# A change to a kernel

A Trainium2 kernel in raw Bass. Each change is traced through the code before it is run; then its result is given, and at the end why.

## The inputs

From the reference program:

~~~python
D_MODEL = 1024
BATCH = 1
SEQ = 256
DEPTH = 2
HEAD_DIM = 64
BLOCK = 128
LRU_WIDTH = D_MODEL // 2
LRU_BLOCKS = 8
LRU_BLOCK = LRU_WIDTH // LRU_BLOCKS
CONV_WIDTH = 4
LRU_C = 8.0
FOX_HEADS = (D_MODEL // 2) // HEAD_DIM
DIL_HEADS = (D_MODEL // 2) // HEAD_DIM
DIL_PATTERN = ((128, 1), (512, 4), (2048, 16))
SWA_Q_HEADS = (D_MODEL // 2) // HEAD_DIM
SWA_KV_HEADS = 2
SWA_WINDOW = 128
MEM_LEN = 256
XA_HEADS = 4
XA_HEAD_DIM = D_MODEL // XA_HEADS
D_FF = 4 * D_MODEL
ROPE_THETA = 10000.0
EPS = 1e-6
N_EVEN = (DEPTH + 1) // 2
N_ODD = DEPTH // 2
FOX_W = FOX_HEADS * HEAD_DIM
DIL_W = DIL_HEADS * HEAD_DIM
SWA_QW = SWA_Q_HEADS * HEAD_DIM
SWA_KW = SWA_KV_HEADS * HEAD_DIM
AB_IN = 2 * LRU_WIDTH + 3 * FOX_W + FOX_HEADS
AB_MIX = LRU_WIDTH + FOX_W
CD_IN = 3 * DIL_W + SWA_QW + 2 * SWA_KW
CD_MIX = DIL_W + SWA_QW
DEPTH_2 = 1
GRID_W = 64
N_Q_HEADS = 8
N_KV_HEADS = 2
ATTN_WIDTH = N_Q_HEADS * HEAD_DIM
KV_WIDTH = N_KV_HEADS * HEAD_DIM
Q_BLOCK = 128
DN_HEADS = 8
def setup_inputs(seed=0):
    out = dict(first_inputs(seed))
    for name, value in second_inputs(seed + 1).items():
        if name != "x":
            out[name + "_2"] = value
    return out
def setup_inputs(seed=0):
    import zlib
    import numpy as np
    out = dict(_drawn_inputs(seed))
    spreads = {}
    factors = {'lru_b_a': 8.0,
     'lru_b_i': 3.425,
     'cd_sink': 8.0,
     'xa_norm': 3.073,
     'b_ada_2': 5.005,
     'norm1_w_2': 3.358,
     'q_norm_w_2': 8.0,
     'k_norm_w_2': 8.0,
     'dn_norm_w_2': 7.719,
     'norm2_w_2': 3.332}
    for name, (base, spread) in spreads.items():
        noise = np.random.default_rng([zlib.crc32(name.encode()), seed]).standard_normal(out[name].shape)
        drawn = base * np.exp(spread * noise) if base else spread * noise
        out[name] = __import__('jax').numpy.asarray(drawn.astype(out[name].dtype))
    for name, factor in factors.items():
        out[name] = (out[name] * factor).astype(out[name].dtype)
    return out
~~~

## The kernel

This version passes the check below. Parts that the changes do not touch are left out, as marked.

~~~python
import math
from contextlib import ExitStack
import numpy as np
import concourse.bass as bass
from concourse import mybir
F32 = mybir.dt.float32
ALU = mybir.AluOpType
ACT = mybir.ActivationFunctionType
AX = mybir.AxisListType
P = 128
S = 256
D = 1024
DC = D // P
TT = S // P
# ... lines 15 to 38 left out
for _name, _n in (("ones", P), ("eps", 1), ("ident", P), ("rot2", P),
                  ("cum", 2 * P), ("cos2", S), ("sin2", S), ("neg", 2 * P), ("slot", CAP), ("ehd", DC * 16),
                  ("rot1", P), ("cos1", S), ("sin1", S), ("m_fox", 2 * S), ("m_dil", 2 * S), ("m_swa", 2 * S)):
# ... lines 42 to 44 left out
def constants():
# ... lines 46 to 63 left out
    put("rot1", rotation(64))
# ... lines 65 to 70 left out
    put("cos1", np.cos(ang))
    put("sin1", np.sin(ang))
# ... lines 73 to 93 left out
def dense_units(a):
# ... lines 95 to 98 left out
    def matrix(w, n=D, c0=0):
        for c in range(c0, c0 + n, 512):
            unit(w, 0, D, c, min(512, c0 + n - c))
    matrix(a["ab_w_in"], 2560)
    matrix(a["ab_w_out"])
    for layer in range(2):
        if layer:
# ... lines 106 to 113 stand in the diff
            if i in ADA_AFTER:
                ada_units[len(units)] = len(ada_units)
                unit(a["w_ada_2"], 0, D, 512 * (len(ada_units) - 1), 512)
        for c in range(0, D, 512):
            for r in range(0, FF, D):
                unit(a["mlp_w_down"][layer], r, D, c, 512)
    for c0 in (1280, 768, 0):
        unit(a["w_in_2"], 0, D, c0, 512)
    unit(a["w_kv_2"], 0, D, 0, 384)
    for c0 in (1792, 2304):
        unit(a["w_in_2"], 0, D, c0, 512)
    gates_at = len(units)
    unit(a["w_in_2"], 0, D, 2848, 512)
    unit(a["w_in_2"], 0, D, 3360, 512)
    for c0 in (3872, 4384):
        unit(a["w_in_2"], 0, D, c0, 512)
    unit(a["w_attn_up_2"], 0, 512, 0, D)
    unit(a["w_dn_up_2"], 0, 512, 0, D)
    matrix(a["w_o_2"])
    return units, ada_units, gates_at
def program(nc, a, out, plan):
    ctx = ExitStack()
    with ctx:
# ... lines 137 to 141 left out
        xTt, hTt, side = sb("xT", DC * S), sb("hT", DC * S), sb("side", 2080)
        cols, cons, small_w = sb("cols", NCOL), sb("cons", NCON), sb("small_w", 64 + 256 + 128)
        arena, lru_w_, rtp = sb("arena", 13104), sb("lru_w", 1024), sb("root_pairs", 1024)
        more, rt, rs, sml = sb("more", 1280), sb("root", S), sb("rstd", S), sb("sml", 760)
        pb = ctx.enter_context(nc.psum_tensor("pb", [P, 8, 512], F32))
        def view(t, at, *shape):
            v = t[:, at:at + math.prod(shape)]
            if len(shape) == 2:
                return v.rearrange("p (a b) -> p a b", a=shape[0])
            if len(shape) == 3:
                return v.rearrange("p (a b c) -> p a b c", a=shape[0], b=shape[1])
            return v
# ... lines 154 to 156 left out
        def con(name, *shape):
            return view(cons, CONS[name][0], *(shape or (CONS[name][1],)))
        ident, ones, eps = con("ident"), con("ones"), con("eps")
        cum, neg = con("cum", 2, P), con("neg", 2, P)
        ehd = con("ehd", DC, 16)
        LATE = CONS["rot1"][0]
        w_f, w_ba, w_rt = view(small_w, 0, DC, 8), view(small_w, 64, DC, 32), view(small_w, 320, DC, NE)
        xT, hT, memT = view(xTt, 0, DC, S), view(hTt, 0, DC, S), view(side, 0, DC, S)
        qT, kT, vt, yT = (view(arena, 2048 * i, *((2, 1024) if i == 2 else (DC, S))) for i in range(4))
        sm, pr, pT = view(arena, 8192, 2, 2, S), view(arena, 9216, 2, 2, S), view(arena, 10240, 2, 512)
        sq = view(arena, 8192, DC, S)
        mn = yT
        up, uc = view(side, 0, 4, 259), view(side, 1040, 4, S)
        gt = view(arena, 6144, 4, S)
        lru_w = view(lru_w_, 0, 8, P)
        l_r, l_i, l_a = view(side, 0, 4, S), view(arena, 8192, 4, S), view(arena, 9216, 4, S)
        l_g = view(lru_w_, 0, 4, S)
# ... lines 174 to 180 stand in the diff
        dz = view(arena, 6144, 4, S)
        tA, tB = view(arena, 7168, 4, S), view(arena, 8192, 4, S)
        cth, dzt = view(arena, 5120, 4, S), view(more, 0, 4, S)
        gq, gk, gv = view(side, 0, 4, S), view(arena, 3072, 2, S), view(arena, 3584, 2, P)
        ra2, rb2 = view(arena, 4096, 2, S), view(arena, 4608, 2, S)
        gaT, d_o = view(side, 1024, 4, S), view(side, 0, 4, S)
        ktok, vtok = view(arena, 9216, 2, 512), view(arena, 10240, 2, 512)
        sqk, gsq, gksq = view(arena, 7168, DC, S), view(lru_w_, 0, 4, S), view(rtp, 0, 2, S)
        s_A, s_L, s_R, s_tmp = arena[:, 7168:8192], arena[:, 8192:9216], arena[:, 11312:12336], arena[:, 3840:4096]
        s_RT = s_A
        Tc, T64 = view(arena, 12336, 16, NB), view(arena, 5120, 16, 2 * NB)
        Xc, X6c = view(rtp, 0, 16, NB), view(lru_w_, 0, 16, 2 * NB)
        d_qg, d_kg = view(cons, LATE, 8, P), view(cons, LATE + 1024, 8, P)
        d_kd, d_S = view(arena, 4096, 2, 8, HD), view(arena, 11312, 2, 8, HD)
        d_vf, d_vs, d_v2 = view(more, 0, 2, 8, HD), view(arena, 7168, 2, 8, HD), view(arena, 8192, 2, 8, HD)
        osq = view(arena, 8192, 4, S)
        dnT = view(arena, 3072, 4, S)
        h2t, xe = view(arena, 0, 2, 1024), view(arena, 2048, DC, 512)
        rw = [arena[0:NE, 6144 + S * i:6144 + S * (i + 1)] for i in range(4)]
        Ph, Pq = view(arena, 10240, 2, 512), view(side, 1024, 2, 2 * P)
        tg, hg = view(arena, 7168, 2, S), view(arena, 7680, 2, S)
        hgT, yq, PGq = view(arena, 8192, 2, 2, P), view(arena, 8704, 2, S), view(arena, 9216, 2, S)
        sat = [0]
        def small(*shape):
            v = view(sml, sat[0], *shape)
# ... lines 206 to 224 left out
        d_LT, d_AT, d_TT = (view(ring, i * UNIT, 2, 16, P) for i in (LSLOT, ASLOT, TSLOT))
# ... lines 226 to 235 left out
        for e in range(NE):
            for j in range(NU):
                units.append((a["w_experts"][NU * e + j], D, 512))
                slot_of.append(ESLOT[j])
        nth = [slot_of[:u + 1].count(slot_of[u]) for u in range(len(units))]
        sga, sgd = view(ring, GSLOT * UNIT, DC, S), view(ring, GSLOT * UNIT + DC * S, DC, S)
# ... lines 242 to 252 left out
        rot_ready = sem("rotated")
# ... lines 254 to 270 left out
        one_ready, tt_zero, t64_zero, solved = sem("identity"), sem("diagonals_zeroed"), sem("wide_zeroed"), sem("solved")
# ... lines 272 to 278 left out
        STAGES = [("fox", 8), ("xa0", 4), ("dil", 8), ("swa", 8), ("xa1", 4), ("gqa", 8)]
        HEADS = dict(STAGES)
        FIRST_HEAD = {}
        for _s, _h in STAGES:
# ... lines 283 to 288 stand in the diff
            return 8 * (h % 2) + 2 * (h // 2)
        def rows_of(g, n=NB):
            return slice(n * g, n * g + n)
        def copied(eng, *names):
            for name in names:
                b, _, use = fillings[name]
                eng.wait_ge(freed[b], use)
        def outs(stage):
            step = 1 if stage in WIDE else 2
            return [f"o{FIRST_HEAD[stage] + h}" for h in range(0, HEADS[stage], step)]
# ... lines 299 to 303 left out
        def _(pe):
            at, bank, norms, hs = [0], [0], [0], [0]
            def fill(name, b=None):
                if b is None:
# ... lines 308 to 314 left out
            def mark(ins, name, complete=True, u=None):
                b, _, use = fillings[name]
                marks[b] += 1
                ins.then_inc(filled[b], 1)
                if complete:
                    fillings[name] = (b, marks[b], use)
                if u is not None:
                    unit_read[u] = (b, marks[b])
            def take():
                while at[0] in ada_units:
                    at[0] += 1
                u = at[0]
                at[0] += 1
                pe.wait_ge(loaded[slot_of[u]], 16 * nth[u])
                return slot_ap(u), u
            def mm(o, l, r, st, sp):
                return nc.tensor.matmul(o, l, r, start=st, stop=sp)
# ... lines 332 to 335 left out
            def columns(tag, rhs, kc=DC, ready=None):
                w, u = take()
                nt = w.shape[2] // P
                for b in range(0, nt, 2):
                    ps = fill(f"{tag}{b // 2}")
                    for j in range(2):
                        for k in range(kc):
                            if ready is not None and b == 0 and j == 0:
                                ready(k)
                            last = mm(ps[:, j * S:(j + 1) * S], w[:, k, (b + j) * P:(b + j + 1) * P],
                                      rhs[:, k, :], k == 0, k == kc - 1)
                    mark(last, f"{tag}{b // 2}", u=u if b + 2 >= nt else None)
            def rows(tag, lhs, w, u, c0, n):
                for t in range(TT):
                    ps = fill(f"{tag}{t}")
                    for k in range(DC):
                        last = mm(ps[:, 0:n], lhs[:, k, t * P:(t + 1) * P], w[:, k, c0:c0 + n], k == 0, k == DC - 1)
                    mark(last, f"{tag}{t}", u=u if t == TT - 1 else None)
            def twice(tag, w):
                for g in range(2):
                    ps = fill(f"{tag}{g}")
                    for k in range(DC):
                        last = mm(ps[:, 0:S], w[:, k, g * P:(g + 1) * P], hT[:, k, :], k == 0, k == DC - 1)
                    mark(last, f"{tag}{g}")
            def norm(tag, sq=sq):
                ps = fill(f"norm_{tag}")
                for c in range(DC):
                    pe.wait_ge(norm_sq, 8 * norms[0] + c + 1)
                    last = mm(ps[:, 0:S], ones, sq[:, c, :], c == 0, c == DC - 1)
# ... lines 365 to 367 left out
            def gates(n, part, parts, b=None):
                if part == 0:
                    if n % 2 == 0:
                        gate_unit[0] = take()
                    gate_unit[1] = fill(f"sg{n // 2}_{n % 2}", b)
                (w, u), ps = gate_unit
                for m in range(2 * DC * part // parts, 2 * DC * (part + 1) // parts):
                    j, k = divmod(m, DC)
                    c = 2 * (n % 2) + j
                    last = mm(ps[:, j * S:(j + 1) * S], w[:, k, c * P:(c + 1) * P], hT[:, k, :], k == 0, k == DC - 1)
                if part == parts - 1:
                    mark(last, f"sg{n // 2}_{n % 2}", u=u if n % 2 else None)
            proj = {}
            def open_projection(tag):
                proj["w"] = [take(), take()]
                proj["tag"] = tag
                proj["banks"] = [fill(f"{tag}{b // 2}_{b % 2}", b) for b in range(4)]
            def project(k, half_=None, first=False, final=False):
                for c in range(DC) if half_ is None else range(4 * half_, 4 * half_ + 4):
                    w, u = proj["w"][c // 4]
                    last = nc.tensor.matmul(proj["banks"][c // 2][:, (c % 2) * S:(c % 2 + 1) * S],
                                            w[:, k, (c % 4) * P:(c % 4 + 1) * P], yT[:, k, :],
# ... lines 390 to 392 left out
            def between_fox(h, part):
                if h < 4:
                    if part == 0:
                        pe.wait_ge(lru_out, h + 1)
                    project(h, part, first=h == 0)
                elif h < 6:
                    copied(pe, f"o{2 * (h - 4)}")
                    project(h, part)
                elif h + part == 7:
                    copied(pe, "o4")
                    project(6, h - 6)
            def between_cd(base, h, part):
                g = base + h
                if g >= 2 and (g + part) % 2 == 1:
                    c = (g - 2) // 2
                    copied(pe, f"o{FIRST_HEAD['dil'] + 2 * c}")
                    project(c, 1 - part, first=c == 0)
            def between_cross(stage, h, part):
                if h and (h > 1 or part):
# ... lines 412 to 418 stand in the diff
                    if wide:
                        return [(qT[:, 2 * h + j, :], kT[:, 2 * h + j, :]) for j in range(2)]
                    if stage in ("fox", "dil"):
                        return [(qT[r, h // 2, :], kT[r, h // 2, :])]
                    if stage == "swa":
                        return [(qT[r, 4 + h // 2, :], kT[r, 4 + h // 4, :])]
                    return [(gq[r, h // 2, :], gk[r, h // 4, :])]
                def values(h, kb):
                    if wide:
                        return [vt[:, kb, 256 * h + P * j:256 * h + P * (j + 1)] for j in range(2)]
                    if stage in ("fox", "dil"):
                        return [vt[:, kb, HD * h:HD * h + HD]]
                    if stage == "swa":
                        return [vt[:, kb, 512 + HD * (h // 4):512 + HD * (h // 4) + HD]]
                    return [gv[:, kb, HD * (h // 4):HD * (h // 4) + HD]]
                def scores(h):
                    n = h0 + h
                    ps = fill(f"s{n}", 4 + n % 2)
                    for qb in range(2):
# ... lines 438 to 440 left out
                        for j, (q, k) in enumerate(ops):
                            last = mm(o, q[:, qb * P:(qb + 1) * P], k[:, 0:nk], j == 0,
                                      j == len(ops) - 1 and stage != "fox")
                        if stage == "fox":
                            last = mm(o, ident[0:8, h:h + 1].broadcast_to([8, P]), cc[:, 0:nk], False, True)
# ... lines 446 to 458 left out
                def weigh(h):
# ... lines 460 to 464 left out
                    for j in range(2 if wide else 1):
                        o = ps[:, j * S:(j + 1) * S] if wide else ps[half(h), 0:S]
                        mm(o, values(h, 0)[j], pT[:, n % 2, 0:S], True, False)
                        lo = P if causal else 0
                        last = mm(o[:, lo:S], values(h, 1)[j], pT[:, n % 2, S:2 * S - lo], False, True)
                    if wide or h % 2:
                        mark(last, f"o{n if wide else n - 1}")
# ... lines 472 to 477 stand in the diff
                    if between is not None:
                        between(h, 0)
# ... lines 480 to 482 left out
                    if stage == "gqa" and h < 6:
                        gates(3 + h // 2, 2 * (h % 2) + 1, 4)
                    if between is not None:
                        between(h, 1)
# ... lines 487 to 489 left out
            def gate_up(e):
                ps = fill(f"gu{e}", e % 2)
                for m in range(4):
                    w, u = take()
                    w = w.rearrange("p (k q n) -> p k q n", k=2, q=4)
                    for k in range(2):
                        for q in range(4):
                            last = mm(ps[quad(q), :], xe[:, 2 * m + k, e * CAP:(e + 1) * CAP], w[:, k, q, :],
                                      m == 0 and k == 0, m == 3 and k == 1)
                    mark(last, f"gu{e}", m == 3, u)
            def turn_gates(e):
                pe.wait_ge(PG_ready, e + 1)
                ps = fill(f"pg{e}", 2)
                for t in range(TT):
# ... lines 504 to 511 left out
            def down(e):
                copied(pe, f"ht{e}")
                ps = fill(f"dn{e}", 3)
                for m in range(2):
                    w, u = take()
                    w = w.rearrange("p (f q n) -> p f q n", f=4, q=4)
                    for i in range(4):
                        f = 4 * m + i
                        for q in range(4):
                            last = mm(ps[quad(q), 0:S], hgT[:, e % 2, f % 2, (f // 2) * CAP:(f // 2 + 1) * CAP], w[:, i, q, :],
# ... lines 522 to 534 left out
            ready = chunk_wait(h_ready)
            ps = fill("ab_f")
            for k in range(DC):
                ready(k)
                last = mm(ps[0:8, 0:S], w_f[:, k, :], hT[:, k, :], k == 0, k == DC - 1)
            mark(last, "ab_f")
            columns("ab_u", hT)
            columns("ab_gate", hT)
            pe.wait_ge(lru_w_in, 16)
            pe.wait_ge(late_in, 16)
            for c in range(4):
                pe.wait_ge(uc_ready, c + 1)
                ps = fill(f"lr{c}")
                for j in range(2):
                    last = mm(ps[:, j * S:(j + 1) * S], lru_w[:, 4 * j + c, :], uc[:, c, :], True, True)
# ... lines 550 to 562 stand in the diff
                if layer == 0:
                    norm("mem")
                pe.wait_ge(mn_ready, 8 * (layer + 1))
# ... lines 566 to 582 stand in the diff
                project(7, final=True)
            def modulation(i):
                pe.wait_ge(ada_ready, i + 1)
                ps = fill(f"ada{i}", 4)
                for f in range(4):
                    last = mm(ps[:, f:f + 1], ada_acc[:, i % 4, f * P:(f + 1) * P], ones[:, 0:1], True, True)
                mark(last, f"ada{i}")
            def mlp(layer):
                norm(f"mlp{layer}")
                ready = chunk_wait(h_ready)
                for i in range(8):
                    columns(f"up{layer}_{i}_", hT, ready=ready if i == 0 else None)
                    if i in ADA_TURN:
                        modulation(6 * layer + ADA_TURN.index(i))
                for side_ in range(2):
                    names = [f"dn{layer}_{side_}_{f}" for f in range(4)]
                    banks = [fill(nm, f) for f, nm in enumerate(names)]
                    for g in range(4):
                        w, u = take()
                        for f in range(4):
                            for k in range(DC):
                                if side_ == 0 and f == 0 and k % 2 == 0:
                                    pe.wait_ge(hid_ready, 16 * layer + 4 * g + k // 2 + 1)
                                last = mm(banks[f][:, 0:S], w[:, k, f * P:(f + 1) * P],
# ... lines 607 to 614 left out
            ready = chunk_wait(h_ready)
            def turned(*rs):
                for r in rs:
# ... lines 618 to 644 stand in the diff
            cross(1)
            mlp(1)
            norm("final")
            norm("n1")
            ready = chunk_wait(h_ready)
            ps = fill("ba")
            for t in range(TT):
                for k in range(DC):
                    if t == 0:
                        ready(k)
                    last = mm(ps[:, 32 * t:32 * t + 32], hT[:, k, t * P:(t + 1) * P], w_ba[:, k, :], k == 0, k == DC - 1)
            mark(last, "ba")
            columns("dk", hT)
            columns("dq", hT)
            columns("aq", hT)
            pe.wait_ge(g_ready, 1)
            ps = fill("gc")
            for t in range(TT):
                for d in range(2):
                    mm(ps[:, 16 * t + 8 * d:16 * t + 8 * d + 8], cum[:, d, :], gl[:, t, 8 * d:8 * d + 8], True, True)
                last = mm(ps[:, 32 + 16 * t:48 + 16 * t], ones, gl[:, t, :], True, True)
            mark(last, "gc")
            def head_sums(tag, chunks, b=None):
                ps = fill(f"{tag}_sum", b)
                for i, (c, sq_, count) in enumerate(chunks):
                    pe.wait_ge(l2_sq, count)
                    last = mm(ps[0:16, 0:S], ehd[:, c, :], sq_, i == 0, i == len(chunks) - 1)
                mark(last, f"{tag}_sum")
            def head_spread(tag, order, inverse, count, b=None):
                pe.wait_ge(inv_ready, count)
                for r in order:
                    ps = fill(f"{tag}{r}", None if b is None else b + r)
                    for j in range(2):
                        c = 2 * (2 * r + j)
                        for i in range(2):
                            last = mm(ps[half(i), j * S:(j + 1) * S], ident[0:16, c + i:c + i + 1].broadcast_to([16, HD]),
# ... lines 681 to 684 left out
            w, u = take()
            twice("ak", w)
            head_spread("l2", (2, 3, 0, 1), rs[0:16, :], 1)
            rows("av", hT, w, u, 2 * P, P)
            def triangle(h):
                r, c = half(h), h // 2
                ps = fill(f"kk{h}", 4 + 2 * (h % 2))
                for t in range(TT):
                    tok = slice(t * P, (t + 1) * P)
                    mm(ps[:, t * P:(t + 1) * P], cv[r, 4 + c, tok], cv[r, 4 + c, tok], True, True)
                    last = mm(ps[:, (2 + t) * P:(3 + t) * P], cv[r, 4 + c, tok], cv[r, c, tok], True, True)
                mark(last, f"kk{h}")
                ps = fill(f"gr{h}", 5 + 2 * (h % 2))
                for d in range(2):
                    for t in range(TT):
                        j = 2 * d + t
                        last = mm(ps[:, j * P:(j + 1) * P],
# ... lines 702 to 704 left out
            for i, tag in enumerate(("dv", "dz")):
                w, u = take()
                for c in range(4):
# ... lines 708 to 711 left out
                    for k in range(DC):
                        last = mm(ps[:, j * S:(j + 1) * S], w[:, k, c * P:(c + 1) * P], hT[:, k, :], k == 0, k == DC - 1)
# ... lines 714 to 719 left out
            for r in range(3):
                copied(pe, f"qn{r}")
                ps = fill(f"rotg{r}")
                mark(mm(ps, con("rot2"), PAIRS[r], True, True), f"rotg{r}")
            gates(2, 0, 1)
            def gqa_ready():
                pe.wait_ge(rot_ready, 10)
                copied(pe, "av0", "av1")
            attention("gqa", gqa_ready)
            pe.wait_ge(cvs_ready, 3)
            for i in range(2):
                for t in range(TT):
# ... lines 732 to 856 left out
            columns("wo0_", sga, ready=lambda k: pe.wait_ge(mg_ready, k // 2 + 1))
            columns("wo1_", sga)
            norm("n2")
            ready = chunk_wait(h_ready)
# ... lines 861 to 867 left out
            for t in range(TT):
                for i in range(2):
                    ps = fill(f"h2_{t}{i}")
                    for c in range(4):
                        last = nc.tensor.transpose(ps[:, c * P:(c + 1) * P], hT[:, 4 * i + c, t * P:(t + 1) * P], ident)
# ... lines 873 to 875 left out
            for t in range(TT):
# ... lines 877 to 880 left out
            for t in range(TT):
# ... lines 882 to 885 left out
            for c in range(DC):
                ps = fill(f"xe{c}")
                for t in range(TT):
                    last = mm(ps, h2t[:, t, c * P:(c + 1) * P], Ph[:, t, :], t == 0, t == 1)
# ... lines 890 to 903 left out
        def pairs(ps):
# ... lines 905 to 908 left out
        def _(sp):
# ... lines 910 to 934 left out
            for u in range(len(units)):
                w, nr, ncol = units[u]
                at = slot_of[u] * UNIT
                if u == 2:
                    sp.dma_start(lru_w_[:, :], a["lru_w"]).then_inc(lru_w_in, 16)
# ... lines 940 to 949 left out
                elif before is not None:
# ... lines 951 to 961 left out
                             xT[:, 2 * c:2 * c + 2, :]).then_inc(out_sent, 16)
            sp.wait_ge(out_sent, 64)
        @block.gpsimd
        def _(pool):
            pool.wait_ge(lru_out, 4)
            pool.dma_start(memT, a["memT"].rearrange("(c p) t -> p c t", p=P)).then_inc(mem_in, 16)
            nc.gpsimd.memset(s_R, 0.0).then_inc(one_ready, 1)
            pool.wait_ge(one_ready, 1)
            nc.gpsimd.memset(s_R[:, 0:NB * NB:NB + 1], 1.0).then_inc(one_ready, 1)
            b, m = unit_read[GATES_AT - 4]
            pool.wait_ge(filled[b], m)
# ... lines 973 to 1000 left out
        def _(act):
# ... lines 1002 to 1008 left out
            def copy(name, dst, src=lambda ps: ps, scale=1.0):
                ps, free = full(act, name)
                fn(dst, src(ps), ACT.Copy, scale=scale).then_inc(free, 1)
            def squares(src, names=None, signal=None, base=0, dst=sq):
                for c in range(DC):
                    if names is not None:
                        copied(act, names[c])
                    if signal is not None:
                        act.wait_ge(signal, base + c + 1)
                    fn(dst[:, c, :], src[:, c, :], ACT.Square).then_inc(norm_sq, 1)
            def root(tag):
                ps, free = full(act, f"norm_{tag}")
                fn(rt[:, :], ps[:, 0:S], ACT.Sqrt, scale=1.0 / D, bias=eps).then_inc(free, 1)
            def residual(tag):
                return [f"{tag}{c // 4}_{c % 4 // 2}" for c in range(DC)]
            pcount = [0]
            def gates(n):
# ... lines 1026 to 1032 stand in the diff
                    e = n % 2
                    act.wait_ge(mx_ready, n + 1)
                    ps, free = full(act, f"s{n}")
                    for qb in range(2):
                        nk = P if causal and qb == 0 else S
                        src = sm[:, e, qb, 0:nk] if causal else pairs(ps)[:, qb, :]
                        ins = fn(pr[:, e, qb, 0:nk], src, ACT.Exp, bias=nmx[:, e, qb:qb + 1],
                                 accum_out=den[:, e, qb:qb + 1])
                        if not causal and qb:
                            ins.then_inc(free, 1)
                    if stage == "swa":
                        ins = fn(es[:, e, :], nmx[:, e, :], ACT.Exp, bias=col("sink", h))
                    if causal:
                        ins.then_inc(p_ready, 1)
                def turned(h):
                    n = h0 + h
                    ps, _ = full(act, f"t{n}")
                    w = 384 if causal else 512
                    b = fillings[f"t{n}"][0]
                    fn(pT[:, n % 2, 0:w], ps[:, 0:w], ACT.Copy).then_inc(freed[b], 1)
                exps(0)
# ... lines 1054 to 1059 stand in the diff
                    elif h % 2:
                        copy(f"o{h0 + h - 1}", out_of(h // 2), lambda ps: ps[:, 0:S])
                    if stage == "gqa" and h in (1, 3, 5):
                        gates(3 + h // 2)
# ... lines 1064 to 1074 left out
            for i in range(2):
                copy(f"ab_u{i}", up[:, 2 * i:2 * i + 2, 3:3 + S], pairs)
            act.wait_ge(sp_abs, 2)
            fn(fz[1], fz[0], ACT.Exp, scale=-1.0).then_inc(sp_exp, 1)
            for i in range(2):
                copy(f"ab_gate{i}", gt[:, 2 * i:2 * i + 2, :], pairs)
# ... lines 1081 to 1085 left out
            copy("ab_q0", qT[:, 0:2, :], pairs, 0.125)
# ... lines 1087 to 1090 left out
            fn(l_r, l_r, ACT.Tanh).then_inc(la_ready, 1)
            copy("ab_q1", qT[:, 2:4, :], pairs, 0.125)
            act.wait_ge(lw_ready, 1)
# ... lines 1094 to 1102 stand in the diff
                    squares(memT)
                    root("mem")
                squares(xT, names)
                for j in range(2):
                    copy(f"xk{layer}_0_{j}", kT[:, 2 * j:2 * j + 2, :], pairs)
# ... lines 1108 to 1119 stand in the diff
                for n in range(16):
                    copied(act, f"up{layer}_{n // 2}_{n % 2}")
                    fn(hid[:, 2 * n:2 * n + 2, :], pairs(hrelu[:, n % 2, :]), ACT.Square).then_inc(hid_ready, 1)
            cross(0, residual("abo"))
# ... lines 1124 to 1126 left out
            for i in range(2):
                copy(f"cd_qc{i}", zr[:, 2 * i:2 * i + 2, :], pairs, 0.125)
            for i in range(2):
# ... lines 1130 to 1142 stand in the diff
            squares(xT, [f"dn1_{c // 4}_{c % 4}" for c in range(DC)])
            root("final")
            squares(xT, signal=fin_ready)
# ... lines 1146 to 1157 left out
            for i in range(2):
                copy(f"dk{i}", cp[:, 4 + 2 * i:6 + 2 * i, 2:2 + S], pairs)
# ... lines 1160 to 1163 left out
            copy("dq0", cp[:, 0:2, 2:2 + S], pairs)
# ... lines 1165 to 1167 left out
            copy("dq1", cp[:, 2:4, 2:2 + S], pairs)
            copy("aq0", gq[:, 0:2, :], pairs)
# ... lines 1170 to 1173 left out
            copy("aq1", gq[:, 2:4, :], pairs)
# ... lines 1175 to 1184 left out
            for t in range(TT):
                copy(f"av{t}", gv[:, t, :], lambda ps: ps[:, 0:P])
            for h in range(8):
# ... lines 1188 to 1195 left out
                if h in (1, 3):
                    copy(f"dv{h // 2}", cp[:, 7 + h:9 + h, 2:2 + S], pairs)
                if h in (5, 7):
                    i = h // 2 - 2
                    ps, _ = full(act, f"dz{i}")
                    fn(dzt[:, 2 * i:2 * i + 2, :], pairs(ps), ACT.Tanh, scale=0.5).then_inc(dzt_ready, 1)
# ... lines 1202 to 1206 left out
            attention("gqa", lambda c: gaT[:, c, :])
            for t in range(TT):
                copy(f"tok0{t}", ktok[:, t, :])
            for t in range(TT):
# ... lines 1211 to 1229 left out
            for b in range(2):
                for e in range(2):
                    copy(f"do{e}{b}", d_o[half(e), 2 * b:2 * b + 2, :], lambda ps: pairs(ps[half(e), :]))
# ... lines 1233 to 1240 left out
            for t in range(TT):
# ... lines 1242 to 1244 left out
            for t in range(TT):
# ... lines 1246 to 1256 left out
        def _(dve):
# ... lines 1258 to 1263 left out
            def invert(tag):
                copied(dve, f"norm_{tag}")
                link(V.reciprocal(rs[:, :], rt[:, :]))
            def norm(tag, gain, dst=None, signal=None):
                invert(tag)
                for c in range(DC):
                    V.scalar_tensor_tensor((hT if dst is None else dst)[:, c, :], xT[:, c, :], gain(c), rs[:, :],
                                           ALU.mult, ALU.mult).then_inc(h_ready if signal is None else signal, 1)
            def shifted_norm(tag, gain, shift):
                invert(tag)
                for c in range(DC):
                    link(V.scalar_tensor_tensor(hT[:, c, :], xT[:, c, :], gain[:, c:c + 1], rs[:, :], ALU.mult, ALU.mult))
                    V.tensor_scalar(hT[:, c, :], hT[:, c, :], modc[:, shift + c:shift + c + 1], None, ALU.add).then_inc(h_ready, 1)
            def add(tag):
                for i in range(4):
                    ps, free = full(dve, f"{tag}{i // 2}_{i % 2}")
                    V.tensor_tensor(xT[:, 2 * i:2 * i + 2, :], xT[:, 2 * i:2 * i + 2, :], pairs(ps), ALU.add).then_inc(free, 1)
            def log1p(t, e_count, res, z):
# ... lines 1282 to 1286 left out
                link(V.tensor_scalar(t[2], t[1], 1.0 / 17, None, ALU.mult))
                for k in (15, 13, 11, 9, 7, 5, 3):
                    link(V.scalar_tensor_tensor(t[2], t[2], 1.0 / k, t[1], ALU.add, ALU.mult))
# ... lines 1290 to 1296 stand in the diff
                    e = n % 2
                    ps, free = full(dve, f"s{n}")
                    if mask is None:
                        V.tensor_reduce(nmx[:, e, :], pairs(ps), AX.X, ALU.max, negate=True).then_inc(mx_ready, 1)
                        return
                    for qb in range(2):
                        nk = P if qb == 0 else S
                        start = col("sink", h) if stage == "swa" else NEG
                        ins = V.tensor_tensor_reduce(
                            out=sm[:, e, qb, 0:nk], in0=ps[:, qb * S:qb * S + nk], in1=con(mask, 2, S)[:, qb, 0:nk],
                            scale=1.0, scalar=start, op0=ALU.add, op1=ALU.max, accum_out=mxr[:, e, qb:qb + 1])
                    ins.then_inc(free, 1)
                    copied(dve, f"s{n}")
                    V.tensor_scalar(nmx[:, e, :], mxr[:, e, :], -1.0, None, ALU.mult).then_inc(mx_ready, 1)
                def scale(h):
                    n = h0 + h
                    e = n % 2
                    if mask is None:
                        copied(dve, f"s{n}")
                    else:
                        masked[0] += 1
                        dve.wait_ge(p_ready, masked[0])
                    if stage == "swa":
                        link(V.tensor_tensor(den[:, e, :], den[:, e, :], es[:, e, :], ALU.add))
                    link(V.reciprocal(den[:, e, :], den[:, e, :]))
                    for qb in range(2):
                        nk = P if mask and qb == 0 else S
                        ins = V.tensor_scalar(pr[:, e, qb, 0:nk], pr[:, e, qb, 0:nk], den[:, e, qb:qb + 1], None, ALU.mult)
                    ins.then_inc(pn_ready, 1)
                row_max(0)
# ... lines 1327 to 1332 stand in the diff
            masked = [0]
            dve.wait_ge(small_in, 48)
            link(V.tensor_scalar(sp_t[3], col("lam", 0, 4), -1.0, None, ALU.mult))
# ... lines 1336 to 1380 left out
            for c in range(4):
                ins = V.tensor_tensor_scan(l_i[:, c, :], l_a[:, c, :], uc[:, c, :], 0.0, ALU.mult, ALU.add)
                link(ins)
                V.scalar_tensor_tensor(yT[:, c, :], l_i[:, c, :], 0.5, gt[:, c, :], ALU.mult, ALU.mult).then_inc(lru_out, 1)
            attention("fox")
            add("abo")
            def cross(layer):
                if layer == 0:
                    invert("mem")
                    link(V.tensor_tensor(memT, memT, rs[:, :].unsqueeze(1).broadcast_to([P, DC, S]), ALU.mult))
                for c in range(DC):
                    V.tensor_scalar(mn[:, c, :], memT[:, c, :], col(f"mem_norm{layer}", c), None, ALU.mult).then_inc(mn_ready, 1)
                norm(f"xa{layer}", lambda c: col(f"xa_norm{layer}", c))
                attention(f"xa{layer}")
                add(f"xo{layer}_")
# ... lines 1396 to 1429 left out
            def rotate(name, z, dst, cs, sn, ta, tb):
                ps, free = full(dve, name)
                both = lambda t: con(t).unsqueeze(1).broadcast_to([P, 2, S])
                V.tensor_tensor(ta, z, both(cs), ALU.mult)
                V.tensor_tensor(tb, pairs(ps), both(sn), ALU.mult).then_inc(free, 1)
                copied(dve, name)
                V.tensor_tensor(dst, ta, tb, ALU.add).then_inc(rot_ready, 1)
            cross(0)
# ... lines 1438 to 1448 stand in the diff
            mlp(1)
            norm("final", lambda c: col("final_norm", c), xT, fin_ready)
            dve.wait_ge(fin_ready, 8)
# ... lines 1452 to 1474 left out
            for t in range(TT):
# ... lines 1476 to 1487 left out
            for t in range(TT):
# ... lines 1489 to 1499 left out
            head_inverse("l2", rs[0:16, :], rt[0:16, :])
            for r in (2, 3, 0, 1):
                ps, free = full(dve, f"l2{r}")
                z = cv[:, 2 * r:2 * r + 2, :]
                V.scalar_tensor_tensor(z, z, 0.0625 if r < 2 else 0.5, pairs(ps), ALU.mult, ALU.mult).then_inc(free, 1)
# ... lines 1505 to 1530 left out
            for i in range(2):
                ps, free = full(dve, f"dz{i}")
                dve.wait_ge(dzt_ready, i + 1)
                V.scalar_tensor_tensor(dz[:, 2 * i:2 * i + 2, :], dzt[:, 2 * i:2 * i + 2, :], 1.0, pairs(ps),
                                       ALU.add, ALU.mult).then_inc(free, 1)
            head_inverse("qn", QINV, QROOT)
            for r in range(3):
                ps, free = full(dve, f"qn{r}")
                z = PAIRS[r]
                V.scalar_tensor_tensor(z, z, wq8 if r < 2 else col("k_norm"), pairs(ps), ALU.mult, ALU.mult).then_inc(free, 1)
            silu(2)
            for r in range(3):
                dve.wait_ge(rot_ready, 7 + r)
# ... lines 1544 to 1603 left out
            for r in range(2):
                ps, free = full(dve, f"on{r}")
                o = d_o[:, 2 * r:2 * r + 2, :]
                V.scalar_tensor_tensor(o, o, col("dn_norm"), pairs(ps), ALU.mult, ALU.mult).then_inc(free, 1)
# ... lines 1608 to 1610 left out
            for tag, dst in (("au", sga), ("du", sgd)):
                for b in range(4):
# ... lines 1613 to 1616 left out
                    V.scalar_tensor_tensor(z, z, 1.0, pairs(ps), ALU.add, ALU.mult).then_inc(free, 1)
# ... lines 1618 to 1657 left out
            def gated(e):
                V.tensor_tensor(Pq[:, e % 2, :].rearrange("p (t q r) -> p t q r", t=TT, q=4),
                                Ph[:, :, e * CAP:(e + 1) * CAP].unsqueeze(2).broadcast_to([P, TT, 4, CAP]),
                                aff[:, :, e:e + 1].unsqueeze(3).broadcast_to([P, TT, 4, CAP]), ALU.mult).then_inc(PG_ready, 1)
# ... lines 1662 to 1684 left out
def kernel(**inputs):
# ... lines 1686 to 1736 left out
    for u, (w, r0, nr, c0, ncol) in enumerate(units):
        part = w[r0:r0 + nr, c0:c0 + ncol].reshape(nr // P, P, ncol).transpose(1, 0, 2)
# ... lines 1739 to 1747 left out
~~~

## The check

Each version is built for the chip and then run in the instruction-level simulator with its race detector on. The run must end, and the outputs must be finite and agree with the reference within bounds. A version can fail by a data race, a semaphore race, a deadlock, NaN or inf, wrong values, a read of memory that it has not written, or a refusal by the build. The simulator fills memory that was never written with NaN and refuses most reads of bytes that still belong to an earlier tile. The race detector takes semaphore waits and drains, with what follows from them, as order. Queue order serves between TensorE's matmuls and transposes, except in the row-tile case below; on another engine it does not order a compute instruction's write after an earlier compute instruction's read, whatever the distance. It also counts as data races, when nothing orders them, two engines on one PSUM bank and 32-partition quadrant, reads included; two matmuls from different row tiles of one tiling mode into one bank and quadrant; and two Pool instructions in which different Q7 cores both read or both write the same 16 partitions, the cores being counted from each operand's start partition. A wait on an engine's compute instruction covers its earlier compute instructions. Most reads of SBUF or PSUM bytes last written under another tensor's name are refused, padding included.

## Change 1, to the kernel above

~~~diff
--- before.py
+++ after.py
@@ -106,8 +106,9 @@
             matrix(a["cd_w_in"], 2048)
             unit(a["cd_w_kv"], 0, D, 0, 384)
             matrix(a["cd_w_out"])
-        matrix(a["xa_w_kv"][layer], 2 * D)
+        matrix(a["xa_w_kv"][layer])
         matrix(a["xa_w_q"][layer])
+        matrix(a["xa_w_kv"][layer], D, D)
         matrix(a["xa_w_o"][layer])
         for i in range(8):
             unit(a["mlp_w_up"][layer], 0, D, 512 * i, 512)
@@ -174,7 +175,7 @@
         fz = [arena[0:8, 1024 + S * i:1024 + S * (i + 1)] for i in range(4)]
         fy = [arena[0:8, 3072 + S * i:3072 + S * (i + 1)] for i in range(4)]
         cc = fy[3]
-        zr, ra, rb = view(arena, 6144, 14, S), view(arena, 9728, 2, S), view(arena, 10240, 2, S)
+        zr, zd, ra, rb = view(arena, 6144, 8, S), view(arena, 11264, 6, S), view(lru_w_, 0, 2, S), view(lru_w_, 512, 2, S)
         hid, hrelu = view(arena, 0, FC, S), view(arena, 10240, 2, 512)
         ada_acc = view(arena, 8192, 4, 512)
         cv, cp = view(arena, 0, 12, S), view(arena, 8192, 12, 260)
@@ -283,6 +284,8 @@
             FIRST_HEAD[_s] = sum(HEADS[s] for s in FIRST_HEAD)
         CAUSAL = {"fox": "m_fox", "dil": "m_dil", "swa": "m_swa"}
         WIDE = ("xa0", "xa1")
+        def unrotated(r):
+            return zr[:, 2 * r:2 * r + 2, :] if r < 4 else zd[:, 2 * r - 8:2 * r - 6, :]
         PAIRS = [gq[:, 0:2, :], gq[:, 2:4, :], gk]
         QROOT, QINV = rtp[0:16, 512:768], rtp[0:16, 768:1024]
         def at_n(h):
@@ -412,7 +415,7 @@
                     k = 2 * (h - 1) - 1 + part
                     copied(pe, f"o{FIRST_HEAD[stage] + k // 2}")
                     project(k, first=k == 0)
-            def attention(stage, ready, between=None):
+            def attention(stage, ready, between=None, late=None):
                 h0, heads, causal, wide = FIRST_HEAD[stage], HEADS[stage], stage in CAUSAL, stage in WIDE
                 def operands(h):
                     r = half(h)
@@ -472,6 +475,8 @@
                 ready()
                 scores(0)
                 scores(1)
+                if late is not None:
+                    late()
                 for h in range(heads):
                     if stage == "gqa" and h < 6:
                         gates(3 + h // 2, 2 * (h % 2), 4)
@@ -550,13 +555,15 @@
                 mark(last, f"lr{c}")
             columns("ab_q", hT)
             columns("ab_k", hT)
-            w, u = take()
-            rows("ab_v", hT, w, u, 0, 512)
             def fox_ready():
-                copied(pe, *(f"ab_{t}{i}" for t in "qkv" for i in range(2)))
+                copied(pe, *(f"ab_{t}{i}" for t in "qk" for i in range(2)))
                 pe.wait_ge(f_ready, 1)
-            open_projection("abo")
-            attention("fox", fox_ready, between_fox)
+            def fox_late():
+                w, u = take()
+                rows("ab_v", hT, w, u, 0, 512)
+                open_projection("abo")
+                copied(pe, "ab_v0", "ab_v1")
+            attention("fox", fox_ready, between_fox, fox_late)
             copied(pe, "o6")
             project(7, final=True)
             def cross(layer):
@@ -566,17 +573,19 @@
                 columns(f"xk{layer}_0_", mn)
                 norm(f"xa{layer}")
                 columns(f"xk{layer}_1_", mn)
-                for i in range(2):
-                    w, u = take()
-                    rows(f"xv{layer}_{i}_", mn, w, u, 0, 512)
                 ready = chunk_wait(h_ready)
                 columns(f"xq{layer}_0_", hT, ready=ready)
                 columns(f"xq{layer}_1_", hT)
-                open_projection(f"xo{layer}_")
                 stage = f"xa{layer}"
+                def late():
+                    for i in range(2):
+                        w, u = take()
+                        rows(f"xv{layer}_{i}_", mn, w, u, 0, 512)
+                    open_projection(f"xo{layer}_")
+                    copied(pe, *(f"xv{layer}_{i}_{j}" for i in range(2) for j in range(2)))
                 attention(stage, lambda: copied(
-                    pe, *(f"x{t}{layer}_{i}_{j}" for t in "qkv" for i in range(2) for j in range(2))),
-                    lambda h, part: between_cross(stage, h, part))
+                    pe, *(f"x{t}{layer}_{i}_{j}" for t in "qk" for i in range(2) for j in range(2))),
+                    lambda h, part: between_cross(stage, h, part), late)
                 project(5)
                 copied(pe, *outs(stage))
                 project(6)
@@ -618,27 +627,28 @@
                     copied(pe, *(("cd_qc0", "cd_qc1", "cd_kc0", "cd_kc1", "cd_qd0", "cd_qd1")[r:r + 1]
                                  or ("cd_kd0", "cd_kd1")))
                     ps = fill(f"rot{r}")
-                    mark(mm(ps, con("rot1"), zr[:, 2 * r:2 * r + 2, :], True, True), f"rot{r}")
+                    mark(mm(ps, con("rot1"), unrotated(r), True, True), f"rot{r}")
             columns("cd_qc", hT, ready=ready)
             columns("cd_kc", hT)
             turned(0, 1)
             w, u = take()
             rows("cd_vc", hT, w, u, 0, 512)
             turned(2, 3)
-            columns("cd_qd", hT)
-            w, u = take()
-            twice("cd_kd", w)
-            turned(4, 5)
-            rows("cd_vd", hT, w, u, 2 * P, P)
-            turned(6)
             def dil_ready():
                 copied(pe, "cd_vc0", "cd_vc1")
                 pe.wait_ge(rot_ready, 4)
+            def dil_late():
+                columns("cd_qd", hT)
+                w, u = take()
+                twice("cd_kd", w)
+                turned(4, 5)
+                rows("cd_vd", hT, w, u, 2 * P, P)
+                turned(6)
+                open_projection("cdo")
             def swa_ready():
                 copied(pe, "cd_vd0", "cd_vd1")
                 pe.wait_ge(rot_ready, 7)
-            open_projection("cdo")
-            attention("dil", dil_ready, lambda h, part: between_cd(0, h, part))
+            attention("dil", dil_ready, lambda h, part: between_cd(0, h, part), dil_late)
             attention("swa", swa_ready, lambda h, part: between_cd(8, h, part))
             copied(pe, *outs("swa"))
             project(7, final=True)
@@ -1026,7 +1036,7 @@
                 ps, free = full(act, f"sg{n // 2}_{n % 2}")
                 dst = (sga, sgd)[n // 4]
                 fn(dst[:, 2 * (n % 4):2 * (n % 4) + 2, :], pairs(ps), ACT.Tanh, scale=0.5).then_inc(free, 1)
-            def attention(stage, out_of):
+            def attention(stage, out_of, late=None):
                 h0, heads, causal, wide = FIRST_HEAD[stage], HEADS[stage], stage in CAUSAL, stage in WIDE
                 def exps(h):
                     n = h0 + h
@@ -1054,6 +1064,8 @@
                 for h in range(heads):
                     if h + 1 < heads:
                         exps(h + 1)
+                    if h == 0 and late is not None:
+                        late()
                     turned(h)
                     if wide:
                         copy(f"o{h0 + h}", yT[:, 2 * h:2 * h + 2, :], pairs)
@@ -1094,9 +1106,10 @@
             fn(l_r, l_r, ACT.Sqrt, scale=0.5).then_inc(lx_ready, 1)
             for i in range(2):
                 copy(f"ab_k{i}", kT[:, 2 * i:2 * i + 2, :], pairs)
-            for t in range(TT):
-                copy(f"ab_v{t}", vt[:, t, 0:512])
-            attention("fox", lambda c: yT[:, 4 + c, :])
+            def fox_late():
+                for t in range(TT):
+                    copy(f"ab_v{t}", vt[:, t, 0:512])
+            attention("fox", lambda c: yT[:, 4 + c, :], fox_late)
             def cross(layer, names):
                 if layer == 0:
                     act.wait_ge(mem_in, 16)
@@ -1108,12 +1121,13 @@
                 root(f"xa{layer}")
                 for j in range(2):
                     copy(f"xk{layer}_1_{j}", kT[:, 4 + 2 * j:6 + 2 * j, :], pairs)
-                for i in range(2):
-                    for t in range(TT):
-                        copy(f"xv{layer}_{i}_{t}", vt[:, t, 512 * i:512 * (i + 1)])
                 for i in range(4):
                     copy(f"xq{layer}_{i // 2}_{i % 2}", qT[:, 2 * i:2 * i + 2, :], pairs, 1.0 / 16)
-                attention(f"xa{layer}", None)
+                def late():
+                    for i in range(2):
+                        for t in range(TT):
+                            copy(f"xv{layer}_{i}_{t}", vt[:, t, 512 * i:512 * (i + 1)])
+                attention(f"xa{layer}", None, late)
             def mlp(layer):
                 squares(xT, residual(f"xo{layer}_"))
                 root(f"mlp{layer}")
@@ -1130,13 +1144,14 @@
                 copy(f"cd_kc{i}", zr[:, 4 + 2 * i:6 + 2 * i, :], pairs)
             for t in range(TT):
                 copy(f"cd_vc{t}", vt[:, t, 0:512])
-            for i in range(2):
-                copy(f"cd_qd{i}", zr[:, 8 + 2 * i:10 + 2 * i, :], pairs, 0.125)
-            for g in range(2):
-                copy(f"cd_kd{g}", zr[:, 12 + g, :], lambda ps: ps[:, 0:S])
-            for t in range(TT):
-                copy(f"cd_vd{t}", vt[:, t, 512:640], lambda ps: ps[:, 0:P])
-            attention("dil", lambda c: yT[:, c, :])
+            def dil_late():
+                for i in range(2):
+                    copy(f"cd_qd{i}", zd[:, 2 * i:2 * i + 2, :], pairs, 0.125)
+                for g in range(2):
+                    copy(f"cd_kd{g}", zd[:, 4 + g, :], lambda ps: ps[:, 0:S])
+                for t in range(TT):
+                    copy(f"cd_vd{t}", vt[:, t, 512:640], lambda ps: ps[:, 0:P])
+            attention("dil", lambda c: yT[:, c, :], dil_late)
             attention("swa", lambda c: yT[:, 4 + c, :])
             cross(1, residual("cdo"))
             mlp(1)
@@ -1290,7 +1305,7 @@
                 link(V.scalar_tensor_tensor(t[2], t[2], 1.0, t[0], ALU.add, ALU.mult))
                 link(V.tensor_scalar(t[0], z, 0.0, None, ALU.max))
                 link(V.scalar_tensor_tensor(res, t[2], 2.0, t[0], ALU.mult, ALU.add))
-            def attention(stage, between=None):
+            def attention(stage, between=None, late=None):
                 h0, heads, mask = FIRST_HEAD[stage], HEADS[stage], CAUSAL.get(stage)
                 def row_max(h):
                     n = h0 + h
@@ -1327,6 +1342,8 @@
                 for h in range(heads):
                     if h + 1 < heads:
                         row_max(h + 1)
+                    if h == 0 and late is not None:
+                        late()
                     scale(h)
                     if between is not None:
                         between(h)
@@ -1438,11 +1455,13 @@
             mlp(0)
             norm("cd", lambda c: col("cd_norm", c))
             dsts = [qT[:, 0:2, :], qT[:, 2:4, :], kT[:, 0:2, :], kT[:, 2:4, :], qT[:, 4:6, :], qT[:, 6:8, :], kT[:, 4:6, :]]
-            for r in range(7):
-                if r:
-                    dve.wait_ge(rot_ready, r)
-                rotate(f"rot{r}", zr[:, 2 * r:2 * r + 2, :], dsts[r], "cos1", "sin1", ra, rb)
-            attention("dil")
+            def rotations(*rs):
+                for r in rs:
+                    if r:
+                        dve.wait_ge(rot_ready, r)
+                    rotate(f"rot{r}", unrotated(r), dsts[r], "cos1", "sin1", ra, rb)
+            rotations(0, 1, 2, 3)
+            attention("dil", late=lambda: rotations(4, 5, 6))
             attention("swa")
             add("cdo")
             cross(1)
~~~

### Trace

1. The diff in order.
   - Unit list: the second half of `xa_w_kv` moves after `xa_w_q`.
   - Views: `zr` shrinks to arena 6144..8192. New `zd` is arena 11264, 6 by 256. `ra`, `rb` move to `lru_w_`.
   - `unrotated(r)` picks `zr` for r<4, else `zd`.
   - PE `attention` gains `late`, called after `scores(1)`.
   - PE fox: `ab_v` rows and `open_projection("abo")` move into `fox_late`.
   - PE cross: `xv` rows and the projection move into `late`.
   - PE dil: `cd_qd`, `cd_kd`, turns 4 to 6, `cd_vd` and the projection move into `dil_late`.
   - ACT: `late` after `exps(1)`; copies of `ab_v`, `xv`, and `cd_qd`/`cd_kd` (into `zd`) with `cd_vd` move there.
   - DVE: `late` after `row_max(1)`; rotations 4 to 6 move there.

2. Unit order against use. Cross takes on PE: `xk0`, `xk1` (two units of `xa_w_kv` columns 0..1023), `xq0`, `xq1`, then `xv0`, `xv1`, then two projection units. The list now reads kv first half (2), q (2), kv second half (2), o (2). It matches. Fox: the units are q, k, v then the two `ab_w_out`, still taken in that order. For cd, vc, qd, kd/vd then `cd_w_out`: unchanged. The unit count is also unchanged, so `gates_at` and the `ada_units` keys stay put.

3. Could the late fills deadlock? For fox, PE issues s0 and s1 in banks 4 and 5, then fills `ab_v`. DVE releases both with `row_max(0)` and `row_max(1)` (`ins.then_inc(free, 1)`), before its own `late`. ACT runs `exps(0)`, `exps(1)`, then copies `ab_v0`, `ab_v1`; those exps need only `mx_ready` 1 and 2 of the stage. For xa0, the scores banks are freed by ACT's `exps(0)` and `exps(1)`, again ahead of its `late`. PE then marks `xv`, ACT copies, PE opens the projection on banks 0 to 3 and waits `copied`. For dil: PE fills `cd_qd`, ACT copies into `zd`, PE's `turned(4, 5)` waits on those copies, DVE's `rotations(4, 5, 6)` drain the rot fills. Each engine reaches its late block without needing a result of another's later block. No cycle appears in the printed lines; the bank picker in `fill` is left out.

4. Are values copied before they are read? `weigh(0)` follows `late` on PE. Fox waits `copied(pe, "ab_v0", "ab_v1")`, and cross waits its four `xv` names. In dil, `cd_vc` is waited in `dil_ready`; `cd_vd` is waited in `swa_ready`. The swa query and key parts are covered by `rot_ready` 7. Closed.

5. Does a late matmul read something overwritten? `mn = yT` (6144..8192), and cross outputs go to `yT[:, 2h:2h+2]`. The `xv` rows precede `weigh(0)` on PE, and ACT writes `yT` only after `o` is filled, which covers the earlier PE reads. For dil, `zr` is the same bytes as `yT`; DVE reads `zr` in rotations 0 to 3, and `dil_ready` waits `rot_ready` 4 before any score. ACT's `yT` writes come after. Closed.

6. `ra`, `rb` in `lru_w_`, 0..512 and 512..1024. The weights there were read by PE's `lr` matmuls and the view `l_g` served the LRU. DVE reaches the rotations after fox and cross(0), whose PE fills come after the `lr` matmuls in queue order. Later uses (`gsq`, `X6c`) belong to the second part. Nothing printed conflicts.

7. Bytes of `zd`: 11264 + 1536 = 12800, within arena's 13104. Neighbours: `pT` is 10240..11264, so it ends exactly at `zd`. `hrelu` also ends at 11264 and `ada_acc` at 10240. So the dil scratch `sm`, `pr`, `pT` is clear. Who else holds 11264..12800? `cp` ends at 11312; `s_R` is `arena[:, 11312:12336]`; `Tc` begins at 12336; `d_S` begins at 11312. `zd` contains all of `s_R`.

8. When is `s_R` alive? The Pool block does `pool.wait_ge(lru_out, 4)`, issues the `memT` DMA, then `nc.gpsimd.memset(s_R, 0.0).then_inc(one_ready, 1)`, waits 1, and memsets the stride-(NB+1) positions to 1.0. So an identity is written right after the LRU, before the dil stage. It is kept for the later solve. The old layout left it alone: `zr` ended at 9728, `rb` at 10752, `pT` at 11264, and `cp` (8192 + 12*260 = 11312) ends exactly where `s_R` begins.

9. Is ACT's write to `zd` ordered with those memsets? `copy("cd_qd0", zd[:, 0:2])` writes 11264..11776, overlapping `s_R` from 11312. ACT's chain to Pool: `act.wait_ge(mem_in, 16)` in cross(0). That increment belongs to the DMA issued before the memsets, so it covers neither. `one_ready` is waited on by Pool itself in the printed lines. Pool's next printed wait is `filled` for unit `GATES_AT - 4`, the `w_in_2` unit at column 0 (`aq`), well after dil, so any later Pool signal comes too late to order the memsets before ACT. The Trainium skill's overview says that engines run in parallel and synchronize only through semaphores. The two writes by Pool and ACT are therefore unordered. A wait on `one_ready` in a left-out early line would be the only escape; its natural consumer is the solve.

10. Even if an order existed, the identity would be replaced by `cd_qd` and `cd_kd` projections with no printed rewrite before the solve, giving wrong values.

11. Ranking: the unordered Pool and ACT writes on arena 11312..12336 hold on every schedule as far as the printed waits show, and are met in the dil stage. The damaged identity shows only later, in the solve. The forecast is a data race, with wrong values as the alternative.

Verdict before the run: it fails with a data race (chance of passing: 4 in 100).

### Result

The version failed with a data race.

~~~text
RaceCondition: Single-core race (core 0)
WRITE(arena) without proper synchronization with prior op WRITE(arena) which is Pool instruction #6, but this WRITE is only synchronized with Pool instructions through #4.
Prior Instruction I-6208 :  PL Memset out=[dt.float32@arena_set+11312:[[13104, 128], [1, 1024]]] mode=Const constant=0  update:S[identity]++1
Current Instruction I-6572 : ACT Activation wait:S[bank_filled2]>=19 out=[dt.float32@arena_set+11264:[[13104, 128], [1, 512]]] in=[dt.float32@pb_set+1024:[[4096, 128], [1, 512]], 0, 0.125, 0] func=ActivationFunctionType.Copy  update:S[bank_freed2]++1
~~~

## Trying a fix

Steps 9 and 10 found it. Pool's memset of `s_R` at 11312 is I-6208; ACT's I-6572 copies `cd_qd0` to `zd` from 11264, synchronized through Pool #4 only. The identity must be written after the last use of `zd`, which `rot_ready` 7 marks.

~~~diff
--- before.py
+++ after.py
@@ -976,4 +976,5 @@
             pool.wait_ge(lru_out, 4)
             pool.dma_start(memT, a["memT"].rearrange("(c p) t -> p c t", p=P)).then_inc(mem_in, 16)
+            pool.wait_ge(rot_ready, 7)
             nc.gpsimd.memset(s_R, 0.0).then_inc(one_ready, 1)
             pool.wait_ge(one_ready, 1)
~~~

The seventh rotation follows ACT's copies into `zd` and the PE and DVE reads of it, so both memsets come after them and the identity survives. The `memT` DMA stays ahead of the wait, and later `rot_ready` increments follow the counted ones. The remaining risk is a left-out early consumer of `one_ready`, or an early write to `Tc`, whose bytes 12336 to 12800 `zd` also covers; both look unlikely. Chance of passing: 77 in 100.

The patched version passed the check.

The run confirms that a wait on `rot_ready` 7 before both memsets passes the check; the patched version was not run on a chip. It cures the fault and keeps the whole change. It gives up the early place of the identity memsets, right after the LRU, which let them run beside the stages from fox on. The cause's "must be written after the last use of `zd`" is too strong: a free range for `zd` would also do. Below `pool.wait_ge(filled[b], m)` would be another place for the memsets, as far as the printed lines show (not run). The forecast's "unlikely" on `one_ready` and `Tc` was a guess at left-out lines.

## Why change 1 failed

The deciding rule, from the check and the Trainium skill's overview, is that engines run in parallel and only semaphores order them.

Before the change, the printed `zr`, `ra`, `rb` and `pT` ended at 9728, 10240, 10752 and 11264, below `s_R`.

A chip would likely be harmed too: a memset that finished early would have its identity overwritten by projections before the solve, and a late one would damage `zd` (not run).

The trace in hindsight. Steps 7 to 9 decided it and hold. Step 3 speaks of DVE's own `late` under fox, where DVE's call is `attention("fox")` with none, and nothing rests on it.

Step 9's doubt about a `one_ready` wait in an unprinted line is settled: ACT had none that covered the first memset. Step 3 left the bank picker open; the patched version keeps the moved fills and ends in the simulator, so no deadlock there. Step 10's overwritten identity, a second fault resting partly on unprinted solve lines, is absent from the patched version, whose memsets follow the rotations.

To carry over. When a change moves a view to another range of a shared arena, list every other view over those bytes, including constants another engine writes early for a later stage, and check that a semaphore orders each such access on another engine with the new use. Check also that the new use overwrites no value that is still to be read, since a wait for the memsets before the copies would order the writes and still lose the identity.
